# A change to a kernel

A Trainium2 kernel in Tile for eight cores. Each change is traced through the code before it is run; then its result is given, and at the end why.

## The inputs

From the reference program:

~~~python
D_MODEL = 1024
BATCH = 1
SEQ = 512
DEPTH = 1
PLE_DIM = 256
EPS = 1e-6
GLA_HEADS = 4
GLA_DK = D_MODEL // 2 // GLA_HEADS
GLA_DV = D_MODEL // GLA_HEADS
GLA_RANK = 16
GLA_TAU = 16.0
GLA_CHUNK = 64
GLA_QK_W = GLA_HEADS * GLA_DK
GLA_V_W = GLA_HEADS * GLA_DV
ATT_GROUPS = ((128, 1), (512, 4), (2048, 16))
ATT_HEADS_PER_GROUP = 4
ATT_HEAD_DIM = 128
N_ATT_GROUPS = len(ATT_GROUPS)
N_ATT_HEADS = N_ATT_GROUPS * ATT_HEADS_PER_GROUP
ATT_W = ATT_HEADS_PER_GROUP * ATT_HEAD_DIM
ATT_BLOCK = 128
REL_BUCKETS = 32
REL_MAX_DIST = 2048
D_FF = 4 * D_MODEL
NEG_INF = -1e30
SPLIT_SIZES = (GLA_QK_W, GLA_QK_W, GLA_V_W, GLA_V_W, GLA_RANK,
               N_ATT_GROUPS * 3 * ATT_W, 2 * D_MODEL)
IN_COLS = sum(SPLIT_SIZES)
kernel_name = "hybrid_gla_dilated_attn_gated_block"
_drawn_inputs = setup_float32
def setup_float32(seed: int = 0) -> dict:
    key = jax.random.key(0)
    ks = jax.random.split(key, 20)
    def nrm(k, shape, scale):
        return jax.random.normal(k, shape, jnp.float32) * scale
    return {
        "x": nrm(ks[0], (BATCH, SEQ, D_MODEL), 1.0),
        "p": nrm(ks[1], (DEPTH, BATCH, SEQ, PLE_DIM), 1.0),
        "ln1": 1.0 + nrm(ks[2], (DEPTH, D_MODEL), 0.02),
        "w_in": nrm(ks[3], (DEPTH, D_MODEL, IN_COLS), D_MODEL ** -0.5),
        "w_a2": nrm(ks[4], (DEPTH, GLA_RANK, GLA_QK_W), GLA_RANK ** -0.5),
        "b_a": nrm(ks[5], (DEPTH, GLA_QK_W), 0.1),
        "gla_gn": 1.0 + nrm(ks[6], (DEPTH, GLA_V_W), 0.02),
        "w_o_gla": nrm(ks[7], (DEPTH, GLA_V_W, D_MODEL), GLA_V_W ** -0.5),
        "w_o_attn": nrm(ks[8], (DEPTH, ATT_W, D_MODEL), ATT_W ** -0.5),
        "w_out": nrm(ks[9], (DEPTH, D_MODEL, D_MODEL), D_MODEL ** -0.5),
        "ln2": 1.0 + nrm(ks[10], (DEPTH, D_MODEL), 0.02),
        "w_mlp1": nrm(ks[11], (DEPTH, D_MODEL, D_FF), D_MODEL ** -0.5),
        "w_mlp2": nrm(ks[12], (DEPTH, D_FF, D_MODEL), D_FF ** -0.5),
        "ln3": 1.0 + nrm(ks[13], (DEPTH, D_MODEL), 0.02),
        "w_pp": nrm(ks[14], (DEPTH, PLE_DIM, D_MODEL), PLE_DIM ** -0.5),
        "w_pg": nrm(ks[15], (DEPTH, D_MODEL, D_MODEL), D_MODEL ** -0.5),
        "rel_bias": nrm(ks[16], (REL_BUCKETS, N_ATT_HEADS), 0.5),
        "ln_f": 1.0 + nrm(ks[17], (D_MODEL,), 0.02),
    }
def setup_float32(seed=0):
    import zlib
    import numpy as np
    out = dict(_drawn_inputs(seed))
    spreads = {}
    factors = {'ln1': 4.029,
     'b_a': 3.896,
     'gla_gn': 8.0,
     'ln2': 12.282,
     'ln3': 200.0,
     'ln_f': 23.689,
     'rel_bias': 2.988,
     'p': 8.0,
     'w_pp': 8.0,
     'w_pg': 8.0}
    for name, (base, spread) in spreads.items():
        noise = np.random.default_rng([zlib.crc32(name.encode()), seed]).standard_normal(out[name].shape)
        drawn = base * np.exp(spread * noise) if base else spread * noise
        out[name] = __import__('jax').numpy.asarray(drawn.astype(out[name].dtype))
    for name, factor in factors.items():
        out[name] = (out[name] * factor).astype(out[name].dtype)
    return out
def setup_inputs():
    return {k: jnp.asarray(v).astype(jnp.bfloat16) for k, v in setup_float32(0).items()}
~~~

## The kernel

This version passes the check below.

~~~python
from contextlib import ExitStack
import numpy as np
import ml_dtypes
from concourse import mybir, bass
BF = mybir.dt.bfloat16
F32 = mybir.dt.float32
AF = mybir.ActivationFunctionType
ALU = mybir.AluOpType
AX = mybir.AxisListType
EPS = 1e-6
NEG = -1e30
GROUPS = [list(range(8))]
def input_shard_spec():
    c = ("core_a", "core_b", "hbm")
    return {"w_mlp1": (None, None, c), "w_mlp2": (None, c, None)}
def _bucket(n):
    max_exact = 16
    nf = np.maximum(n, 1).astype(np.float32)
    large = max_exact + (np.log(nf / max_exact) / np.log(2048 / max_exact) * 16).astype(np.int32)
    large = np.minimum(large, 31)
    return np.where(n < max_exact, n, large).astype(np.int32)
def _bf(a):
    return np.asarray(a, dtype=np.float32).astype(ml_dtypes.bfloat16)
def _onehot_table():
    oh = np.zeros((33, 3, 384), np.float32)
    m = np.arange(384)
    delta = 255 - m
    for g in range(3):
        if g == 0:
            ok = (delta >= 0) & (delta <= 128)
            dist = np.maximum(delta, 0)
        elif g == 1:
            ok = (delta >= 0) & (delta <= 128)
            dist = np.maximum(delta, 0) * 4
        else:
            ok = (delta >= 0) & (delta <= 127) & (delta % 4 == 0)
            dist = np.maximum(delta, 0) * 4
        b = _bucket(dist)
        for i in range(384):
            if ok[i]:
                oh[b[i], g, i] = 1.0
            else:
                oh[32, g, i] = NEG
    return oh.reshape(33, 3 * 384)
def _perms():
    pm = np.zeros((128, 5, 128), np.float32)
    for r in range(4):
        for mcol in range(128):
            i = mcol % 32
            pm[127 - (4 * i + r), r, mcol] = 1.0
    for mcol in range(128):
        pm[127 - mcol, 4, mcol] = 1.0
    return pm.reshape(128, 640)
def kernel(tc, ins, outs):
    nc = tc.nc
    pid = nc.partition_id()
    h = pid % 4
    c_id = nc.inline_tensor(_bf(np.eye(128, dtype=np.float32)))
    c_pm = nc.inline_tensor(_bf(_perms()))
    c_oh = nc.inline_tensor(_bf(_onehot_table()))
    cm = np.zeros((128, 64), np.float32)
    for a in range(128):
        cm[a, (a % 64):] = 1.0
    c_mask = nc.inline_tensor(_bf(cm))
    SPE = mybir.EngineType.SP
    with tc.sbuf_pool(name="sb", bufs=1) as sb, tc.sbuf_pool(name="wk", bufs=2) as wk, \
            tc.psum_pool(name="ps", bufs=8) as psp, tc.manual_schedule(engines={SPE, mybir.EngineType.Pool, mybir.EngineType.PE}):
        def bank(dt=F32, shape=(128, 512)):
            return psp.tile(list(shape), dt, name="bank", tag="bank")
        class Acc:
            def __init__(self):
                self.first = None
            def mm(self, out, lhsT, rhs, stop=True, **kw):
                i = nc.tensor.matmul(out, lhsT, rhs, start=self.first is None, stop=stop, skip_group_check=True, **kw)
                if self.first is None:
                    self.first = i
                else:
                    tc.add_manual_dep(i.ins, self.first.ins.name,
                                      mybir.DependencyInfo(mybir.DependencyClass.NoSync, mybir.DependencyReason.DATA),
                                      reason="bank start")
                return i
        def after(i, j):
            tc.add_manual_dep(i.ins, j.ins.name,
                              mybir.DependencyInfo(mybir.DependencyClass.NoSync, mybir.DependencyReason.DATA),
                              reason="order")
            return i
        pre_pool = ExitStack()
        pp = pre_pool.enter_context(tc.sbuf_pool(name="pre", bufs=1))
        xt = [pp.tile([128, 1024], BF, name=f"xt{T}") for T in range(4)]
        ident = sb.tile([128, 128], BF, name="ident")
        lnv = sb.tile([32, 128], BF, name="lnv")
        oh = pp.tile([33, 1152], BF, name="oh")
        tab = pp.tile([33, 12], BF, name="tab")
        nc.vector.memset(tab[:], 1.0)
        def load_x(T):
            nc.sync.dma_start(out=xt[T][:], in_=ins["x"][0, 128 * T:128 * T + 128, :])
        def load_ln(i, src):
            nc.sync.dma_start(out=lnv[8 * i:8 * i + 8, :], in_=src.rearrange("(k p) -> k p", p=128))
        load_x(0)
        nc.sync.dma_start(out=ident[:], in_=c_id[:])
        load_ln(0, ins["ln1"][0])
        load_x(1)
        nc.sync.dma_start(out=tab[0:32, :], in_=ins["rel_bias"][:, :])
        nc.sync.dma_start(out=oh[:], in_=c_oh[:])
        load_x(2)
        load_x(3)
        onesb = sb.tile([128, 128], BF, name="onesb")
        nc.vector.memset(onesb[:], 1.0)
        zz = sb.tile([128, 512], BF, name="zz")
        nc.vector.memset(zz[:], 0.0)
        eps = sb.tile([128, 1], F32, name="eps")
        nc.vector.memset(eps[:], EPS)
        ones32 = sb.tile([128, 128], F32, name="ones32")
        nc.vector.memset(ones32[:], 1.0)
        mhalf = sb.tile([128, 4], F32, name="mhalf")
        nc.vector.memset(mhalf[:], -0.5)
        sendO = sb.tile([128, 8, 2, 64], BF, name="sendO")
        sendG = sb.tile([128, 8, 4, 64], BF, name="sendG")
        def warm(n, width=512):
            wb = bank()
            for _ in range(n):
                nc.tensor.matmul(wb[:, 0:width], zz[:, 0:128], zz[:, 0:width], start=True, stop=True)
        tl0 = nc.scalar.preload_act_table_set("natural_log_exp_and_others")
        warm(6)
        ss = sb.tile([128, 4], F32, name="ss")
        rs = sb.tile([128, 4], F32, name="rs")
        hT = pp.tile([128, 8, 512], BF, name="hT")
        identf = sb.tile([128, 128], F32, name="identf")
        lnT = sb.tile([128, 32], F32, name="lnT")
        def square(T, eng):
            junk = pp.tile([128, 1024], BF, name="junk", bufs=2)
            if eng == 0:
                return nc.scalar.activation(out=junk[:], in_=xt[T][:], func=AF.Square, accum_out=ss[:, T:T + 1])
            else:
                return nc.vector.scalar_tensor_tensor(out=junk[:], in0=xt[T][:], scalar=1.0, in1=xt[T][:],
                                               op0=ALU.mult, op1=ALU.mult, accum_out=ss[:, T:T + 1])
        lnp = bank(BF, (128, 32))
        nc.tensor.transpose(lnp[:, 0:8], lnv[0:8, :], ident[0:8, 0:8])
        nc.vector.tensor_copy(out=lnT[:, 0:8], in_=lnp[:, 0:8])
        def half(hb):
            pts = [bank(BF, (128, 4, 256)), bank(BF, (128, 4, 256))]
            for Tl in range(2):
                T = 2 * hb + Tl
                for k in range(8):
                    nc.tensor.transpose(pts[k // 4][:, k % 4, 128 * Tl:128 * Tl + 128], xt[T][:, 128 * k:128 * k + 128], ident[:])
            nc.vector.tensor_tensor(out=hT[:, 0:4, 256 * hb:256 * hb + 256], in0=pts[0][:],
                                    in1=lnT[:, 0:4].unsqueeze(2).broadcast_to([128, 4, 256]), op=ALU.mult)
            for k in range(4):
                ev = nc.scalar.activation(out=hT[:, 4 + k, 256 * hb:256 * hb + 256], in_=pts[1][:, k], func=AF.Copy,
                                          scale=lnT[:, 4 + k:5 + k])
            return ev
        after(square(0, 0), tl0)
        square(1, 1)
        half(0)
        grow = pp.tile([12, 1152], BF, name="grow")
        scr = nc.dram_tensor("scr", [12, 1152], BF)
        sap = scr[:]
        gps = []
        for g in range(3):
            gp = bank(F32, (12, 384))
            nc.tensor.matmul(gp[:], tab[:], oh[:, 384 * g:384 * g + 384], start=True, stop=True)
            gps.append(gp)
        ev = half(1)
        warm(5)
        sqa, sqv = after(square(2, 0), ev), square(3, 1)
        after(nc.scalar.copy(out=grow[:, 0:384], in_=gps[0][:]), sqa)
        after(nc.vector.tensor_copy(out=grow[:, 384:768], in_=gps[1][:]), sqv)
        after(nc.vector.tensor_copy(out=grow[:, 768:1152], in_=gps[2][:]), sqv)
        nc.gpsimd.tensor_copy(out=identf[:], in_=ident[:])
        nc.scalar.activation(out=rs[:], in_=ss[:], func=AF.Ln, scale=1.0 / 1024, bias=eps[:])
        nc.scalar.activation(out=rs[:], in_=rs[:], func=AF.Exp, scale=-0.5)
        rsb = pp.tile([128, 512], F32, name="rsb")
        def spread(vals, name):
            bc = bank(F32, (128, 4, 128))
            for T in range(4):
                dg = wk.tile([128, 128], F32, name=name, tag="dg", bufs=4)
                nc.vector.tensor_scalar(out=dg[:], in0=identf[:], scalar1=vals[:, T:T + 1], scalar2=None, op0=ALU.mult)
                nc.tensor.matmul(bc[:, T], ones32[:], dg[:], start=True, stop=True)
            return bc
        def spread_rs():
            bc = spread(rs, "dgr")
            nc.vector.tensor_copy(out=rsb[:], in_=bc[:].rearrange("p a b -> p (a b)"))
        wi = ins["w_in"][0].rearrange("(k p) n -> p k n", p=128)
        def proj_d(w, c0, width=128):
            ps = bank()
            for k in range(8):
                nc.tensor.matmul(ps[0:width, :], w[:, k, c0:c0 + width], hT[:, k, :], start=k == 0, stop=k == 7)
            return ps
        with tc.If(pid < 4) as cmp:
            with tc.sbuf_pool(name="gla", bufs=1) as ab:
                wa = ab.tile([128, 8, 32], BF, name="wa")
                nc.gpsimd.memset(wa[:], 0.0)
                nc.sync.dma_start(out=wa[:, :, 0:16], in_=wi[:, :, 3072:3088])
                wq = ab.tile([128, 8, 128], BF, name="wq")
                nc.sync.dma_start(out=wq[:], in_=wi[:, :, bass.ds(h * 128, 128)])
                wa2 = ab.tile([128, 128], BF, name="wa2")
                nc.gpsimd.memset(wa2[:], 0.0)
                for j in range(4):
                    nc.sync.dma_start(out=wa2[32 * j:32 * j + 16, :], in_=ins["w_a2"][0][:, bass.ds(h * 128, 128)])
                wk_ = ab.tile([128, 8, 128], BF, name="wkk")
                nc.sync.dma_start(out=wk_[:], in_=wi[:, :, bass.ds(h * 128 + 512, 128)])
                ba = ab.tile([128, 1], BF, name="ba")
                nc.gpsimd.dma_start(out=ba[:], in_=ins["b_a"][0][bass.ds(h * 128, 128)].unsqueeze(1))
                cmask = ab.tile([128, 64], BF, name="cmask")
                nc.sync.dma_start(out=cmask[:], in_=c_mask[:])
                wv = ab.tile([128, 8, 256], BF, name="wv")
                nc.sync.dma_start(out=wv[:], in_=wi[:, :, bass.ds(h * 256 + 1024, 256)])
                wr = ab.tile([128, 8, 256], BF, name="wr")
                nc.sync.dma_start(out=wr[:], in_=wi[:, :, bass.ds(h * 256 + 2048, 256)])
                gn = ab.tile([128, 2], BF, name="gn")
                nc.gpsimd.dma_start(out=gn[:], in_=ins["gla_gn"][0][bass.ds(h * 256, 256)].rearrange("(s p) -> p s", p=128))
                wg = []
                for i in range(2):
                    t = ab.tile([128, 8, 256], BF, name=f"wg{i}")
                    nc.sync.dma_start(out=t[:], in_=wi[:, :, bass.ds(h * 512 + (7696 + 256 * i), 256)])
                    wg.append(t)
                baf = ab.tile([128, 1], F32, name="baf")
                nc.gpsimd.tensor_copy(out=baf[:], in_=ba[:])
                gnh = ab.tile([128, 2], F32, name="gnh")
                nc.gpsimd.tensor_scalar(out=gnh[:], in0=gn[:], scalar1=0.5, scalar2=1.0, op0=ALU.mult, op1=ALU.mult)
                seg = ab.tile([128, 512], F32, name="seg")
                nc.gpsimd.memset(seg[:], 1.0)
                nc.gpsimd.memset(seg[:, ::64], 0.0)
                ATs = ab.tile([128, 4, 128], BF, name="ATs")
                nc.gpsimd.memset(ATs[:], 0.0)
                koP = ab.tile([128, 2, 4, 128], BF, name="koP")
                nc.gpsimd.memset(koP[:], 0.0)
                psa = bank()
                for k in range(8):
                    j = k % 4
                    nc.tensor.matmul(psa[32 * j:32 * j + 32, :], wa[:, k], hT[:, k, :], start=k < 4, stop=k >= 4, tile_position=(0, 32 * j))
                psq = proj_d(wq, 0)
                spread_rs()
                haT = ab.tile([128, 512], BF, name="haT")
                nc.vector.tensor_tensor(out=haT[:], in0=psa[:], in1=rsb[:], op=ALU.mult)
                psk = proj_d(wk_, 0)
                zp = bank()
                nc.tensor.matmul(zp[:], wa2[:], haT[:], start=True, stop=True)
                t1 = ab.tile([128, 512], F32, name="t1")
                nc.scalar.activation(out=t1[:], in_=zp[:], func=AF.Abs, bias=baf[:])
                mn = ab.tile([128, 512], F32, name="mn")
                nc.vector.tensor_scalar(out=mn[:], in0=zp[:], scalar1=baf[:], scalar2=0.0, op0=ALU.add, op1=ALU.min)
                nc.scalar.activation(out=t1[:], in_=t1[:], func=AF.Exp, scale=-1.0)
                nc.scalar.activation(out=t1[:], in_=t1[:], func=AF.Ln, bias=1.0)
                qn = ab.tile([128, 512], F32, name="qn")
                nc.vector.scalar_tensor_tensor(out=qn[:], in0=psq[:], scalar=128 ** -0.5, in1=rsb[:], op0=ALU.mult, op1=ALU.mult)
                nc.vector.tensor_tensor(out=mn[:], in0=mn[:], in1=t1[:], op=ALU.subtract)
                B = ab.tile([128, 512], F32, name="B")
                nc.vector.tensor_tensor_scan(B[:], seg[:], mn[:], 0.0, ALU.mult, ALU.add)
                Bv = B[:].rearrange("p (n c) -> p n c", c=64)
                eb = ab.tile([128, 512], F32, name="eb")
                nc.scalar.activation(out=eb[:], in_=B[:], func=AF.Exp, scale=1.0 / 16)
                enb = ab.tile([128, 512], F32, name="enb")
                nc.scalar.activation(out=enb[:], in_=B[:], func=AF.Exp, scale=-1.0 / 16)
                eo = ab.tile([128, 512], F32, name="eo")
                nc.gpsimd.tensor_tensor(out=eo[:].rearrange("p (n c) -> p n c", c=64),
                                        in0=Bv[:, :, 63:64].broadcast_to([128, 8, 64]), in1=Bv, op=ALU.subtract)
                lexp = nc.scalar.activation(out=eo[:], in_=eo[:], func=AF.Exp, scale=1.0 / 16)
                ebv = eb[:].rearrange("p (n c) -> p n c", c=64)
                kn = ab.tile([128, 512], F32, name="kn")
                nc.vector.tensor_tensor(out=kn[:], in0=psk[:], in1=rsb[:], op=ALU.mult)
                qd = ab.tile([128, 512], BF, name="qd")
                nc.vector.tensor_tensor(out=qd[:], in0=qn[:], in1=eb[:], op=ALU.mult)
                kin = ab.tile([128, 512], BF, name="kin")
                nc.vector.tensor_tensor(out=kin[:], in0=kn[:], in1=enb[:], op=ALU.mult)
                kou = ab.tile([128, 512], BF, name="kou")
                nc.vector.tensor_tensor(out=kou[:], in0=kn[:], in1=eo[:], op=ALU.mult)
                v = ab.tile([128, 4, 256], BF, name="v")
                for T2 in range(2):
                    ps = bank(F32, (128, 2, 256))
                    acc = Acc()
                    for j in range(2):
                        T = 2 * T2 + j
                        for k in range(8):
                            acc.mm(ps[:, j], hT[:, k, 128 * T:128 * T + 128], wv[:, k, :], stop=k == 7)
                    for j in range(2):
                        T = 2 * T2 + j
                        nc.scalar.activation(out=v[:, T], in_=ps[:, j], func=AF.Copy, scale=rs[:, T:T + 1])
                def gate(i):
                    ps = proj_d(wg[i // 2], 128 * (i % 2))
                    gt = ab.tile([128, 512], F32, name="gt", bufs=2)
                    nc.vector.tensor_tensor(out=gt[:], in0=ps[:], in1=rsb[:], op=ALU.mult)
                    nc.scalar.activation(out=sendG[:, :, i, :], in_=gt[:].rearrange("p (r t) -> p r t", t=64), func=AF.Tanh, scale=0.5)
                sg = []
                def rproj(s):
                    ps = proj_d(wr, 128 * s)
                    rr = ab.tile([128, 512], F32, name=f"rr{s}")
                    nc.vector.tensor_tensor(out=rr[:], in0=ps[:], in1=rsb[:], op=ALU.mult)
                    th = ab.tile([128, 512], F32, name=f"th{s}")
                    after(nc.scalar.activation(out=th[:], in_=rr[:], func=AF.Tanh, scale=0.5), lexp)
                    t = ab.tile([128, 512], F32, name=f"sg{s}")
                    nc.vector.scalar_tensor_tensor(out=t[:], in0=th[:], scalar=1.0, in1=rr[:], op0=ALU.add, op1=ALU.mult)
                    sg.append(t)
                rproj(0)
                rproj(1)
                AT = bank(F32, (128, 4, 64))
                accs = [Acc(), Acc()]
                for n in range(8):
                    pr, T = n % 2, n // 2
                    accs[pr].mm(AT[64 * pr:64 * pr + 64, T], kin[:, 64 * n:64 * n + 64], qd[:, 64 * n:64 * n + 64])
                kop = bank(BF, (128, 4, 128))
                for T in range(4):
                    nc.tensor.transpose(kop[:, T], kou[:, 128 * T:128 * T + 128], ident[:])
                for pr in range(2):
                    q0 = 64 * pr
                    nc.vector.tensor_copy(out=koP[q0:q0 + 64, pr], in_=kop[q0:q0 + 64])
                for pr in range(2):
                    q0 = 64 * pr
                    nc.vector.tensor_tensor(out=ATs[q0:q0 + 64, :, q0:q0 + 64], in0=AT[q0:q0 + 64],
                                            in1=cmask[q0:q0 + 64].unsqueeze(1).broadcast_to([64, 4, 64]), op=ALU.mult)
                gate(0)
                Sf = None
                Sb = []
                for n in range(7):
                    pr, T = n % 2, n // 2
                    if n % 2 == 0:
                        up2 = bank(F32, (128, 2, 256))
                        acc = Acc()
                    up = up2[:, n % 2]
                    acc.mm(up, koP[:, pr, T], v[:, T])
                    s_new = ab.tile([128, 256], F32, name=f"S{n}")
                    if n == 0:
                        nc.vector.tensor_copy(out=s_new[:], in_=up)
                    else:
                        nc.vector.scalar_tensor_tensor(out=s_new[:], in0=Sf[:], scalar=ebv[:, n, 63:64], in1=up,
                                                       op0=ALU.mult, op1=ALU.add)
                    Sf = s_new
                    s_b = ab.tile([128, 256], BF, name=f"Sb{n}")
                    nc.gpsimd.tensor_copy(out=s_b[:], in_=s_new[:])
                    Sb.append(s_b)
                gate(1)
                oT = [bank(), bank()]
                accs = [Acc(), Acc()]
                for T in range(4):
                    for s in range(2):
                        accs[s].mm(oT[s][:, 128 * T:128 * T + 128], v[:, T, 128 * s:128 * s + 128], ATs[:, T])
                for n in range(1, 8):
                    for s in range(2):
                        accs[s].mm(oT[s][:, 64 * n:64 * n + 64], Sb[n - 1][:, 128 * s:128 * s + 128],
                                   qd[:, 64 * n:64 * n + 64])
                sq = []
                for s in range(2):
                    t = ab.tile([128, 512], BF, name=f"sq{s}")
                    nc.scalar.activation(out=t[:], in_=oT[s][:], func=AF.Square)
                    sq.append(t)
                o1 = []
                for s in range(2):
                    t = ab.tile([128, 512], F32, name=f"o1{s}")
                    nc.vector.scalar_tensor_tensor(out=t[:], in0=oT[s][:], scalar=gnh[:, s:s + 1], in1=sg[s][:], op0=ALU.mult, op1=ALU.mult)
                    o1.append(t)
                gate(2)
                sqp = bank(F32, (128, 4))
                acc = Acc()
                for T in range(4):
                    for s in range(2):
                        acc.mm(sqp[:, T:T + 1], sq[s][:, 128 * T:128 * T + 128], onesb[:, 0:1], stop=s == 1)
                ro = ab.tile([128, 4], F32, name="ro")
                nc.vector.tensor_scalar(out=ro[:], in0=sqp[:], scalar1=1.0 / 256, scalar2=EPS, op0=ALU.mult, op1=ALU.add)
                nc.gpsimd.tensor_tensor(out=ro[:], in0=ro[:], in1=mhalf[:], op=ALU.pow)
                bc = spread(ro, "dgo")
                for s in range(2):
                    nc.vector.tensor_tensor(out=sendO[:, :, s, :], in0=o1[s][:].rearrange("p (r t) -> p r t", t=64),
                                            in1=bc[:].rearrange("p a b -> p (a b)").rearrange("p (r t) -> p r t", t=64), op=ALU.mult)
                gate(3)
        with cmp.Else():
            with tc.sbuf_pool(name="att", bufs=1) as ab:
                wp = {}
                R = ab.tile([128, 512], BF, name="R")
                pm = ab.tile([128, 640], BF, name="pm")
                wv12 = ab.tile([128, 8, 2, 128], BF, name="wv12")
                order = [(0, 0), (0, 1), (1, 0), (1, 1), (2, 0), (2, 1), (0, 2), (1, 2), (2, 2)]
                for n_, (g, j) in enumerate(order):
                    src = wi[:, :, bass.ds(h * 128 + (3088 + g * 1536 + j * 512), 128)]
                    if j == 2 and g > 0:
                        nc.sync.dma_start(out=wv12[:, :, g - 1, :], in_=src)
                    else:
                        t = ab.tile([128, 8, 128], BF, name=f"w{g}{j}")
                        nc.sync.dma_start(out=t[:], in_=src)
                        wp[g, j] = t
                    if n_ == 3:
                        nc.sync.dma_start(out=scr[:], in_=grow[:])
                    if n_ == 3:
                        nc.sync.dma_start(out=pm[:], in_=c_pm[:])
                        for g in range(3):
                            wd = 256 if g == 0 else 128
                            c0 = 0 if g == 0 else 128 + 128 * g
                            nc.sync.dma_start(out=R[:, c0:c0 + wd],
                                              in_=bass.AP(tensor=sap.tensor, offset=h * 1152 + (g * 4 * 1152 + 384 * g + (128 if g else 0)),
                                                          ap=[[1, 128], [1, wd]]))
                nc.gpsimd.memset(sendO[:], 0.0)
                nc.gpsimd.memset(sendG[:], 0.0)
                negr = ab.tile([1, 128], BF, name="negr")
                nc.vector.memset(negr[:], NEG)
                ind0 = ab.tile([1, 128], BF, name="ind0")
                nc.vector.memset(ind0[:], 0.0)
                nc.vector.memset(ind0[:, 0:32], 1.0)
                qT, kT = {}, {}
                pre = {(0, j): proj_d(wp[0, j], 0) for j in range(2)}
                spread_rs()
                for g in range(3):
                    for j in range(2):
                        ps = pre[g, j] if (g, j) in pre else proj_d(wp[g, j], 0)
                        t = ab.tile([128, 512], BF, name=f"p{g}{j}")
                        if j == 0:
                            nc.vector.scalar_tensor_tensor(out=t[:], in0=ps[:], scalar=128 ** -0.5, in1=rsb[:], op0=ALU.mult, op1=ALU.mult)
                            qT[g] = t
                        else:
                            nc.vector.tensor_tensor(out=t[:], in0=ps[:], in1=rsb[:], op=ALU.mult)
                            kT[g] = t
                rsrp = bank(F32, (128, 4))
                for r in range(4):
                    nc.tensor.matmul(rsrp[:, r:r + 1], rsb[0:1, r::4], ones32[0:1, 0:1], start=True, stop=True)
                rsr = ab.tile([128, 4], F32, name="rsr")
                nc.vector.tensor_copy(out=rsr[:], in_=rsrp[:])
                PT = ab.tile([128, 4, 4, 128], BF, name="PT")
                negm = ab.tile([128, 4], F32, name="negm")
                Z = ab.tile([128, 4], F32, name="Z")
                Ps = []
                def scores(r):
                    S = bank()
                    accs = Acc()
                    accs.mm(S[:, 0:256], pm[:, 128 * r:128 + 128 * r], R[:, 0:256], stop=False)
                    accs.mm(S[:, 256:512], pm[:, 512:640], R[:, 256:512], stop=False)
                    accs.mm(S[:, 0:128], ind0[:], negr[:], stop=False)
                    for g in (1, 2):
                        c0 = 128 + 128 * g
                        accs.mm(S[:, c0:c0 + 128], qT[g][:, r::4], kT[g][:, r::4])
                    for b in range(4):
                        lq = qT[0][:, 128 * b + r:128 * b + 128:4]
                        k0 = max(0, 128 * (b - 1))
                        c0 = 128 if b == 0 else 0
                        accs.mm(S[32 * b:32 * b + 32, c0:256], lq, kT[0][:, k0:128 * b + 128],
                            tile_position=(0, 32 * b))
                    nc.vector.reduce_max(negm[:, r:r + 1], S[:], axis=AX.X, negate=True)
                    P = ab.tile([128, 512], BF, name="P", tag="P", bufs=4)
                    nc.scalar.activation(out=P[:], in_=S[:], func=AF.Exp, bias=negm[:, r:r + 1], accum_out=Z[:, r:r + 1])
                    Ps.append(P)
                def ptrans(r):
                    ptp = bank(BF, (128, 4, 128))
                    for c in range(4):
                        nc.tensor.transpose(ptp[:, c], Ps[r][:, 128 * c:128 * c + 128], ident[:])
                    if r % 2 == 0:
                        nc.vector.tensor_copy(out=PT[:, :, r, :], in_=ptp[:])
                    else:
                        nc.scalar.copy(out=PT[:, :, r, :], in_=ptp[:])
                V0 = ab.tile([128, 4, 128], BF, name="V0")
                V12 = ab.tile([128, 4, 2, 128], BF, name="V12")
                scores(0)
                scores(1)
                v0p = bank(F32, (128, 4, 128))
                acc = Acc()
                for T in range(4):
                    for k in range(8):
                        acc.mm(v0p[:, T], hT[:, k, 128 * T:128 * T + 128], wp[0, 2][:, k], stop=k == 7)
                nc.vector.tensor_tensor(out=V0[:], in0=v0p[:], in1=rs[:].unsqueeze(2).broadcast_to([128, 4, 128]), op=ALU.mult)
                scores(2)
                scores(3)
                ptrans(0)
                ptrans(1)
                rz = ab.tile([128, 4], F32, name="rz")
                for q in range(2):
                    vp = bank(F32, (128, 2, 256))
                    acc = Acc()
                    for j in range(2):
                        for k in range(8):
                            acc.mm(vp[:, j], hT[:, k, 2 * q + j::4], wv12[:, k].rearrange("p a b -> p (a b)"), stop=k == 7)
                    nc.vector.tensor_tensor(out=V12[:, 2 * q:2 * q + 2].rearrange("p j a b -> p j (a b)"), in0=vp[:],
                                            in1=rsr[:, 2 * q:2 * q + 2].unsqueeze(2).broadcast_to([128, 2, 256]), op=ALU.mult)
                    if q == 0:
                        ptrans(2)
                        ptrans(3)
                        nc.vector.reciprocal(rz[:], Z[:])
                rzp = spread(rz, "dgz")
                rzb = ab.tile([128, 4, 128], F32, name="rzb")
                nc.scalar.copy(out=rzb[:], in_=rzp[:])
                O = bank(F32, (128, 4, 128))
                acco = Acc()
                for b in range(4):
                    sl = slice(32 * b, 32 * b + 32)
                    if b > 0:
                        acco.mm(O[:, :, sl], V0[:, b - 1], PT[:, 0, :, sl], stop=False)
                    acco.mm(O[:, :, sl], V0[:, b], PT[:, 1, :, sl], stop=False)
                for r in range(4):
                    acco.mm(O[:, r], V12[:, r, 0], PT[:, 2, r], stop=False)
                    acco.mm(O[:, r], V12[:, r, 1], PT[:, 3, r], stop=True)
                for r in range(4):
                    nc.vector.tensor_tensor(out=sendO[:, :, 0, r::4], in0=O[:, r].rearrange("p (s i) -> p s i", s=8),
                                            in1=rzb[:, r].rearrange("p (s i) -> p s i", s=8), op=ALU.mult)
        def wtile(name, shape):
            return sb.tile(shape, BF, name=name)
        def load(t, src, a0, a1, step=2):
            for a in range(a0, a1, step):
                nc.sync.dma_start(out=t[:, a:a + step], in_=src[:, a:a + step])
        def rows(nm):
            return ins[nm][0].rearrange("(k p) n -> p k n", p=128)
        wog, woa, wout = wtile("wog", [128, 8, 1024]), wtile("woa", [128, 4, 1024]), wtile("wout", [128, 8, 1024])
        w1, w2 = wtile("w1", [128, 8, 512]), wtile("w2", [128, 4, 1024])
        wpg, wpp = wtile("wpg", [128, 8, 1024]), wtile("wpp", [128, 2, 1024])
        xo = sb.tile([64, 1024], BF, name="xo")
        po = sb.tile([64, 256], BF, name="po")
        nc.sync.dma_start(out=xo[:], in_=ins["x"][0][bass.ds(pid * 64, 64), :])
        nc.sync.dma_start(out=po[:], in_=ins["p"][0, 0][bass.ds(pid * 64, 64), :])
        load_ln(1, ins["ln2"][0])
        load_ln(2, ins["ln3"][0])
        load_ln(3, ins["ln_f"])
        load(woa, rows("w_o_attn"), 0, 4)
        load(wog, rows("w_o_gla"), 0, 8)
        load(wout, rows("w_out"), 0, 8)
        pre_pool.close()
        with tc.sbuf_pool(name="late", bufs=1, reuse_waits="tile") as lt:
            lnp2 = bank(BF, (128, 32))
            nc.tensor.transpose(lnp2[:], lnv[:], ident[0:32, 0:32])
            nc.vector.tensor_copy(out=lnT[:, 8:32], in_=lnp2[:, 8:32])
            ln2h = sb.tile([128, 8], F32, name="ln2h")
            nc.gpsimd.tensor_scalar(out=ln2h[:], in0=lnT[:, 8:16], scalar1=0.5, scalar2=1.0, op0=ALU.mult, op1=ALU.mult)
            xop = bank(BF, (128, 8, 64))
            for k in range(8):
                nc.tensor.transpose(xop[:, k], xo[:, 128 * k:128 * k + 128], ident[0:64, 0:64])
            xoT = lt.tile([128, 8, 64], BF, name="xoT")
            nc.vector.tensor_copy(out=xoT[:], in_=xop[:])
            xol = lt.tile([128, 8, 64], F32, name="xol")
            nc.gpsimd.tensor_tensor(out=xol[:], in0=xoT[:], in1=lnT[:, 8:16].unsqueeze(2).broadcast_to([128, 8, 64]), op=ALU.mult)
            pop = bank(BF, (128, 2, 64))
            for k in range(2):
                nc.tensor.transpose(pop[:, k], po[:, 128 * k:128 * k + 128], ident[0:64, 0:64])
            poT = lt.tile([128, 2, 64], BF, name="poT")
            nc.vector.tensor_copy(out=poT[:], in_=pop[:])
            recvG = lt.tile([128, 8, 4, 64], BF, name="recvG")
            recvO = lt.tile([128, 8, 2, 64], BF, name="recvO")
            with tc.collective(replica_groups=GROUPS, shared_outs=[recvG[:], recvO[:]], sems=2) as cc:
                n0 = cc.remote_dma_broadcast_einops(recvO[:], sendO[:], remote_sem=cc.sems[0], rearrange="R p S s t -> S p R s t")
                n1 = cc.remote_dma_broadcast_einops(recvG[:], sendG[:], remote_sem=cc.sems[1], rearrange="R p S s t -> S p R s t")
                warm(10)
                cc.wait_inc(cc.sems[0], n0, acquire=[recvO[:]])
                cc.wait_inc(cc.sems[1], n1, acquire=[recvG[:]])
            nc.vector.tensor_copy(out=w1[0:1, 0, 0:1], in_=recvO[0:1, 0, 0, 0:1])
            load(w1, rows("w_mlp1"), 0, 8, 4)
            load(wpg, rows("w_pg"), 0, 4)
            yg, ya = bank(F32, (128, 8, 64)), bank(F32, (128, 8, 64))
            mixT = lt.tile([128, 8, 64], BF, name="mixT")
            accg, acca = Acc(), Acc()
            rGv = recvG[:].rearrange("p r s t -> p (r s) t")
            for q in range(2):
                for m in range(4 * q, 4 * q + 4):
                    for k in range(4):
                        acca.mm(ya[:, m], woa[:, k, 128 * m:128 * m + 128], recvO[:, 4 + k, 0], stop=k == 3)
                for m in range(4 * q, 4 * q + 4):
                    for k in range(8):
                        accg.mm(yg[:, m], wog[:, k, 128 * m:128 * m + 128], recvO[:, k // 2, k % 2], stop=k == 7)
                sl = slice(4 * q, 4 * q + 4)
                tb = lt.tile([128, 4, 64], F32, name="tb", bufs=2)
                nc.vector.scalar_tensor_tensor(out=tb[:], in0=rGv[:, 8 + 4 * q:12 + 4 * q], scalar=1.0, in1=ya[:, sl], op0=ALU.add, op1=ALU.mult)
                ta = lt.tile([128, 4, 64], F32, name="ta", bufs=2)
                nc.vector.scalar_tensor_tensor(out=ta[:], in0=rGv[:, 4 * q:4 * q + 4], scalar=1.0, in1=yg[:, sl], op0=ALU.add, op1=ALU.mult)
                nc.vector.tensor_tensor(out=mixT[:, sl], in0=ta[:], in1=tb[:], op=ALU.add)
            x1T = lt.tile([128, 8, 64], F32, name="x1T")
            sendX, recvX = [], []
            for q in range(2):
                sendX.append(lt.tile([128, 4, 64], BF, name=f"sendX{q}"))
                recvX.append(lt.tile([128, 8, 4, 64], BF, name=f"recvX{q}"))
            x1p = [bank(F32, (128, 4, 64)), bank(F32, (128, 4, 64))]
            accx = [Acc(), Acc()]
            with tc.collective(replica_groups=GROUPS, shared_outs=[recvX[0][:], recvX[1][:]], sems=2) as cc:
                ni = []
                for kh in range(2):
                    for q in range(2):
                        for m in range(4):
                            mm = 4 * q + m
                            for k in range(4 * kh, 4 * kh + 4):
                                accx[q].mm(x1p[q][:, m], wout[:, k, 128 * mm:128 * mm + 128], mixT[:, k], stop=k == 7)
                        if kh == 1:
                            for m in range(4):
                                mm = 4 * q + m
                                nc.vector.scalar_tensor_tensor(out=sendX[q][:, m], in0=x1p[q][:, m], scalar=ln2h[:, mm:mm + 1],
                                                               in1=xol[:, mm], op0=ALU.mult, op1=ALU.add)
                            ni.append(cc.remote_dma_broadcast_einops(recvX[q][:], sendX[q][:], remote_sem=cc.sems[q], repeat="R p k t -> S p R k t"))
                for q in range(2):
                    sl = slice(4 * q, 4 * q + 4)
                    nc.vector.scalar_tensor_tensor(out=x1T[:, sl], in0=x1p[q][:], scalar=0.5, in1=xoT[:, sl], op0=ALU.mult, op1=ALU.add)
                for q in range(2):
                    cc.wait_inc(cc.sems[q], ni[q], acquire=[recvX[q][:]])
            nc.vector.tensor_copy(out=w2[0:1, 0, 0:1], in_=recvX[1][0:1, 0, 0, 0:1])
            load(w2, rows("w_mlp2"), 0, 4)
            load(wpg, rows("w_pg"), 4, 8)
            load(wpp, rows("w_pp"), 0, 2)
            warm(9)
            def mean_sq(sq, name):
                sp = bank(F32, (128, 64))
                for m in range(8):
                    nc.tensor.matmul(sp[:], onesb[:], sq[:, m], start=m == 0, stop=m == 7)
                return sp
            aT = lt.tile([128, 4, 512], BF, name="aT")
            zb = [bank() for _ in range(4)]
            for q in range(2):
                if q == 1:
                    sq1 = lt.tile([128, 8, 64], BF, name="sq1")
                    nc.scalar.activation(out=sq1[:], in_=x1T[:], func=AF.Square)
                    sp2 = mean_sq(sq1, "sp2")
                    r2 = lt.tile([128, 64], F32, name="r2")
                    nc.vector.tensor_scalar(out=r2[:], in0=sp2[:], scalar1=1.0 / 1024, scalar2=EPS, op0=ALU.mult, op1=ALU.add)
                    nc.vector.reciprocal(r2[:], r2[:])
                    r2l = lt.tile([128, 8, 64], F32, name="r2l")
                    x1l = lt.tile([128, 8, 64], F32, name="x1l")
                    ln3b = lnT[:, 16:24].unsqueeze(2).broadcast_to([128, 8, 64])
                    nc.gpsimd.tensor_tensor(out=r2l[:], in0=r2[:].unsqueeze(1).broadcast_to([128, 8, 64]), in1=ln3b, op=ALU.mult)
                    nc.gpsimd.tensor_tensor(out=x1l[:], in0=x1T[:], in1=ln3b, op=ALU.mult)
                for f in range(4):
                    for k in range(4):
                        nc.tensor.matmul(zb[f][:].rearrange("p (r t) -> p r t", t=64), w1[:, 4 * q + k, 128 * f:128 * f + 128],
                                         recvX[q][:, :, k, :], start=(q == 0 and k == 0), stop=(q == 1 and k == 3))
            for f in range(4):
                rl = lt.tile([128, 512], F32, name="rl", bufs=2)
                nc.scalar.activation(out=rl[:], in_=zb[f][:], func=AF.Relu)
                nc.vector.scalar_tensor_tensor(out=aT[:, f], in0=zb[f][:], scalar=0.0, in1=rl[:], op0=ALU.max, op1=ALU.mult)
            chunks = [(0, 4), (4, 6), (6, 8)]
            sendM = [lt.tile([128, 8, b - a, 64], BF, name=f"sendM{a}") for a, b in chunks]
            recvM = [lt.tile([128, 8, b - a, 64], BF, name=f"recvM{a}") for a, b in chunks]
            with tc.collective(replica_groups=GROUPS, shared_outs=[t[:] for t in recvM], sems=len(chunks)) as cc:
                ni = []
                mp = {}
                for c, (a, b) in enumerate(chunks):
                    if c == 0:
                        for m in range(4):
                            mp[m] = bank()
                        for f in range(4):
                            for m in range(4):
                                nc.tensor.matmul(mp[m][:], w2[:, f, 128 * m:128 * m + 128], aT[:, f], start=f == 0, stop=f == 3)
                    for m in range(a, b):
                        if m >= 4:
                            mp[m] = bank()
                            for f in range(4):
                                nc.tensor.matmul(mp[m][:], w2[:, f, 128 * m:128 * m + 128], aT[:, f], start=f == 0, stop=f == 3)
                        src = mp[m][:].rearrange("p (s t) -> p s t", t=64)
                        if m % 2 == 0:
                            nc.scalar.copy(out=sendM[c][:, :, m - a, :], in_=src)
                        else:
                            nc.vector.tensor_copy(out=sendM[c][:, :, m - a, :], in_=src)
                    ni.append(cc.remote_dma_broadcast_einops(recvM[c][:], sendM[c][:], remote_sem=cc.sems[c], rearrange="R p S m t -> S p R m t"))
                for c in range(len(chunks)):
                    cc.wait_inc(cc.sems[c], ni[c], acquire=[recvM[c][:]])
            ppp = bank(F32, (128, 8, 64))
            acc = Acc()
            for m in range(8):
                for k in range(2):
                    acc.mm(ppp[:, m], wpp[:, k, 128 * m:128 * m + 128], poT[:, k], stop=k == 1)
            pph = lt.tile([128, 8, 64], F32, name="pph")
            tl1 = after(nc.scalar.preload_act_table_set("natural_log_exp_and_others"),
                        nc.scalar.mul(out=pph[:], in_=ppp[:], mul=0.5))
            x2l = lt.tile([128, 8, 64], BF, name="x2l")
            x2 = lt.tile([128, 8, 64], F32, name="x2")
            U = [bank(F32, (128, 4, 64)), bank(F32, (128, 4, 64))]
            accu = [Acc(), Acc()]
            sq2 = lt.tile([128, 8, 64], BF, name="sq2")
            sp3 = bank(F32, (128, 64))
            sms = {}
            def total(c):
                a, b = chunks[c]
                sms[c] = bank(F32, (128, b - a, 64))
                for R_ in range(8):
                    nc.tensor.matmul(sms[c][:], ident[:], recvM[c][:, R_], start=R_ == 0, stop=R_ == 7)
            def residual(c):
                a, b = chunks[c]
                sm = sms[c]
                tl = lt.tile([128, b - a, 64], F32, name=f"tl{c}")
                nc.vector.tensor_tensor(out=tl[:], in0=sm[:], in1=r2l[:, a:b], op=ALU.mult)
                nc.vector.tensor_tensor(out=x2l[:, a:b], in0=tl[:], in1=x1l[:, a:b], op=ALU.add)
                tf = lt.tile([128, b - a, 64], F32, name=f"tf{c}")
                nc.vector.tensor_tensor(out=tf[:], in0=sm[:], in1=r2[:].unsqueeze(1).broadcast_to([128, b - a, 64]), op=ALU.mult)
                nc.vector.tensor_tensor(out=x2[:, a:b], in0=tf[:], in1=x1T[:, a:b], op=ALU.add)
                nc.scalar.activation(out=sq2[:, a:b], in_=x2[:, a:b], func=AF.Square)
            def gate_cols(c):
                a, b = chunks[c]
                for q in range(2):
                    for m in range(4):
                        mm = 4 * q + m
                        for k in range(a, b):
                            accu[q].mm(U[q][:, m], wpg[:, k, 128 * mm:128 * mm + 128], x2l[:, k], stop=k == 7)
            def sums(c):
                a, b = chunks[c]
                for m in range(a, b):
                    nc.tensor.matmul(sp3[:], onesb[:], sq2[:, m], start=m == 0, stop=m == 7)
            total(0)
            residual(0)
            total(1)
            residual(1)
            gate_cols(0)
            total(2)
            residual(2)
            sums(0)
            gate_cols(1)
            sums(1)
            gate_cols(2)
            sums(2)
            r3 = lt.tile([128, 64], F32, name="r3")
            after(nc.scalar.activation(out=r3[:], in_=sp3[:], func=AF.Ln, scale=1.0 / 1024, bias=eps[:]), tl1)
            tl2 = after(nc.scalar.preload_act_table_set("exp_and_others"),
                        nc.scalar.activation(out=r3[:], in_=r3[:], func=AF.Exp, scale=-0.5))
            x3 = lt.tile([128, 8, 64], F32, name="x3")
            x3l = lt.tile([128, 8, 64], BF, name="x3l")
            sq3 = lt.tile([128, 8, 64], BF, name="sq3")
            xk = [bank(BF, (64, 512)), bank(BF, (64, 512))]
            sp4 = bank(F32, (64, 1))
            ths = []
            for q in range(2):
                sl = slice(4 * q, 4 * q + 4)
                ug = lt.tile([128, 4, 64], F32, name="ug", bufs=2)
                nc.vector.tensor_tensor(out=ug[:], in0=U[q][:], in1=r3[:].unsqueeze(1).broadcast_to([128, 4, 64]), op=ALU.mult)
                th = lt.tile([128, 4, 64], F32, name="thf", bufs=2)
                tl3 = after(nc.scalar.activation(out=th[:], in_=ug[:], func=AF.Tanh, scale=0.5), tl2)
                ths.append(th)
            tl4 = after(nc.scalar.preload_act_table_set("natural_log_exp_and_others"), tl3)
            for q in range(2):
                sl = slice(4 * q, 4 * q + 4)
                gp = lt.tile([128, 4, 64], F32, name="gpf", bufs=2)
                nc.vector.scalar_tensor_tensor(out=gp[:], in0=ths[q][:], scalar=1.0, in1=pph[:, sl], op0=ALU.add, op1=ALU.mult)
                nc.vector.tensor_tensor(out=x3[:, sl], in0=gp[:], in1=x2[:, sl], op=ALU.add)
                nc.scalar.activation(out=sq3[:, sl], in_=x3[:, sl], func=AF.Square)
                nc.vector.tensor_tensor(out=x3l[:, sl], in0=x3[:, sl], in1=lnT[:, 24 + 4 * q:28 + 4 * q].unsqueeze(2).broadcast_to([128, 4, 64]), op=ALU.mult)
            for q in range(2):
                for m in range(4):
                    nc.tensor.transpose(xk[q][:, 128 * m:128 * m + 128], x3l[:, 4 * q + m], ident[:])
            for m in range(8):
                nc.tensor.matmul(sp4[:], sq3[:, m], onesb[:, 0:1], start=m == 0, stop=m == 7)
            rf = lt.tile([64, 1], F32, name="rf")
            after(nc.scalar.activation(out=rf[:], in_=sp4[:], func=AF.Ln, scale=1.0 / 1024, bias=eps[0:64]), tl4)
            nc.scalar.activation(out=rf[:], in_=rf[:], func=AF.Exp, scale=-0.5)
            sendF = [lt.tile([64, 512], BF, name=f"sendF{q}") for q in range(2)]
            fin = [lt.tile([64, 8, 512], BF, name=f"fin{q}") for q in range(2)]
            with tc.collective(replica_groups=GROUPS, shared_outs=[fin[0][:], fin[1][:]], sems=2) as cc:
                nc.vector.tensor_scalar(out=sendF[0][:], in0=xk[0][:], scalar1=rf[:], scalar2=None, op0=ALU.mult)
                nc.scalar.activation(out=sendF[1][:], in_=xk[1][:], func=AF.Copy, scale=rf[:])
                ni = []
                for q in range(2):
                    ni.append(cc.remote_dma_broadcast_einops(fin[q][:], sendF[q][:], remote_sem=cc.sems[q], repeat="R p c -> S p R c"))
                for q in range(2):
                    cc.wait_inc(cc.sems[q], ni[q], acquire=[fin[q][:]])
            for hf in range(2):
                nc.sync.dma_start(out=outs[0][0][:, 512 * hf:512 * hf + 512].rearrange("(r q) c -> q r c", q=64),
                                  in_=fin[hf][:])
~~~

## The check

Each version is built for the chip and then run in the instruction-level simulator with its race detector on. The run must end, and the outputs must be finite and agree with the reference within bounds. A version can fail by a data race, a semaphore race, a deadlock, NaN or inf, wrong values, a read of memory that it has not written, or a refusal by the build. The simulator fills memory that was never written with NaN and refuses most reads of bytes that still belong to an earlier tile. Tile gives a tile its slot at its first write; tiles of one tag take their slots in the order in which the code first writes them, while other ready work may be reordered; a deadlock over slots is found when the kernel is built. The race detector takes semaphore waits and drains, with what follows from them, as order. Queue order serves between TensorE's matmuls and transposes, except in the row-tile case below; on another engine it does not order a compute instruction's write after an earlier compute instruction's read, whatever the distance. It also counts as data races, when nothing orders them, two engines on one PSUM bank and 32-partition quadrant, reads included; two matmuls from different row tiles of one tiling mode into one bank and quadrant; and two Pool instructions in which different Q7 cores both read or both write the same 16 partitions, the cores being counted from each operand's start partition. A wait on an engine's compute instruction covers its earlier compute instructions. Most reads of SBUF or PSUM bytes last written under another tensor's name are refused, padding included.

## Change 1, to the kernel above

~~~diff
--- before.py
+++ after.py
@@ -152,23 +152,13 @@
         after(square(0, 0), tl0)
         square(1, 1)
         half(0)
-        grow = pp.tile([12, 1152], BF, name="grow")
-        scr = nc.dram_tensor("scr", [12, 1152], BF)
-        sap = scr[:]
-        gps = []
-        for g in range(3):
-            gp = bank(F32, (12, 384))
-            nc.tensor.matmul(gp[:], tab[:], oh[:, 384 * g:384 * g + 384], start=True, stop=True)
-            gps.append(gp)
+        negr = sb.tile([1, 128], BF, name="negr")
+        nc.vector.memset(negr[:], NEG)
+        ind0 = sb.tile([1, 128], BF, name="ind0")
+        nc.vector.memset(ind0[:], 0.0)
+        nc.vector.memset(ind0[:, 0:32], 1.0)
         ev = half(1)
         warm(5)
-        sqa, sqv = after(square(2, 0), ev), square(3, 1)
-        after(nc.scalar.copy(out=grow[:, 0:384], in_=gps[0][:]), sqa)
-        after(nc.vector.tensor_copy(out=grow[:, 384:768], in_=gps[1][:]), sqv)
-        after(nc.vector.tensor_copy(out=grow[:, 768:1152], in_=gps[2][:]), sqv)
-        nc.gpsimd.tensor_copy(out=identf[:], in_=ident[:])
-        nc.scalar.activation(out=rs[:], in_=ss[:], func=AF.Ln, scale=1.0 / 1024, bias=eps[:])
-        nc.scalar.activation(out=rs[:], in_=rs[:], func=AF.Exp, scale=-0.5)
         rsb = pp.tile([128, 512], F32, name="rsb")
         def spread(vals, name):
             bc = bank(F32, (128, 4, 128))
@@ -177,6 +167,12 @@
                 nc.vector.tensor_scalar(out=dg[:], in0=identf[:], scalar1=vals[:, T:T + 1], scalar2=None, op0=ALU.mult)
                 nc.tensor.matmul(bc[:, T], ones32[:], dg[:], start=True, stop=True)
             return bc
+        def statistics():
+            sqa, sqv = after(square(2, 0), ev), square(3, 1)
+            nc.scalar.activation(out=rs[:], in_=ss[:], func=AF.Ln, scale=1.0 / 1024, bias=eps[:])
+            nc.scalar.activation(out=rs[:], in_=rs[:], func=AF.Exp, scale=-0.5)
+            return sqa, sqv
+        nc.gpsimd.tensor_copy(out=identf[:], in_=ident[:])
         def spread_rs():
             bc = spread(rs, "dgr")
             nc.vector.tensor_copy(out=rsb[:], in_=bc[:].rearrange("p a b -> p (a b)"))
@@ -225,6 +221,7 @@
                 nc.gpsimd.memset(ATs[:], 0.0)
                 koP = ab.tile([128, 2, 4, 128], BF, name="koP")
                 nc.gpsimd.memset(koP[:], 0.0)
+                statistics()
                 psa = bank()
                 for k in range(8):
                     j = k % 4
@@ -364,38 +361,45 @@
                 gate(3)
         with cmp.Else():
             with tc.sbuf_pool(name="att", bufs=1) as ab:
+                hold = ab.tile([1, 8], F32, name="hold")
+                nc.vector.memset(hold[:], 0.0)
+                grow = ab.tile([12, 1152], BF, name="grow")
+                scr = nc.dram_tensor("scr", [12, 1152], BF)
+                sap = scr[:]
                 wp = {}
                 R = ab.tile([128, 512], BF, name="R")
                 pm = ab.tile([128, 640], BF, name="pm")
                 wv12 = ab.tile([128, 8, 2, 128], BF, name="wv12")
                 order = [(0, 0), (0, 1), (1, 0), (1, 1), (2, 0), (2, 1), (0, 2), (1, 2), (2, 2)]
-                for n_, (g, j) in enumerate(order):
-                    src = wi[:, :, bass.ds(h * 128 + (3088 + g * 1536 + j * 512), 128)]
-                    if j == 2 and g > 0:
-                        nc.sync.dma_start(out=wv12[:, :, g - 1, :], in_=src)
-                    else:
-                        t = ab.tile([128, 8, 128], BF, name=f"w{g}{j}")
-                        nc.sync.dma_start(out=t[:], in_=src)
-                        wp[g, j] = t
-                    if n_ == 3:
-                        nc.sync.dma_start(out=scr[:], in_=grow[:])
-                    if n_ == 3:
-                        nc.sync.dma_start(out=pm[:], in_=c_pm[:])
-                        for g in range(3):
-                            wd = 256 if g == 0 else 128
-                            c0 = 0 if g == 0 else 128 + 128 * g
-                            nc.sync.dma_start(out=R[:, c0:c0 + wd],
-                                              in_=bass.AP(tensor=sap.tensor, offset=h * 1152 + (g * 4 * 1152 + 384 * g + (128 if g else 0)),
-                                                          ap=[[1, 128], [1, wd]]))
+                def load_w(n0, n1):
+                    for g, j in order[n0:n1]:
+                        src = wi[:, :, bass.ds(h * 128 + (3088 + g * 1536 + j * 512), 128)]
+                        if j == 2 and g > 0:
+                            nc.sync.dma_start(out=wv12[:, :, g - 1, :], in_=src)
+                        else:
+                            t = ab.tile([128, 8, 128], BF, name=f"w{g}{j}")
+                            nc.sync.dma_start(out=t[:], in_=src)
+                            wp[g, j] = t
+                load_w(0, 4)
                 nc.gpsimd.memset(sendO[:], 0.0)
                 nc.gpsimd.memset(sendG[:], 0.0)
-                negr = ab.tile([1, 128], BF, name="negr")
-                nc.vector.memset(negr[:], NEG)
-                ind0 = ab.tile([1, 128], BF, name="ind0")
-                nc.vector.memset(ind0[:], 0.0)
-                nc.vector.memset(ind0[:, 0:32], 1.0)
                 qT, kT = {}, {}
                 pre = {(0, j): proj_d(wp[0, j], 0) for j in range(2)}
+                sqa, sqv = statistics()
+                for g in range(3):
+                    gp = bank(F32, (12, 384))
+                    nc.tensor.matmul(gp[:], tab[:], oh[:, 384 * g:384 * g + 384], start=True, stop=True)
+                    nc.vector.tensor_copy(out=grow[:, 384 * g:384 * g + 384], in_=gp[:])
+                nc.sync.dma_start(out=scr[:], in_=grow[:])
+                load_w(4, 6)
+                nc.sync.dma_start(out=pm[:], in_=c_pm[:])
+                for g in range(3):
+                    wd = 256 if g == 0 else 128
+                    c0 = 0 if g == 0 else 128 + 128 * g
+                    nc.sync.dma_start(out=R[:, c0:c0 + wd],
+                                      in_=bass.AP(tensor=sap.tensor, offset=h * 1152 + (g * 4 * 1152 + 384 * g + (128 if g else 0)),
+                                                  ap=[[1, 128], [1, wd]]))
+                load_w(6, 9)
                 spread_rs()
                 for g in range(3):
                     for j in range(2):
~~~

### Trace

1. Hunks in order.
 - Hunk 1: `grow`, `scr`, `sap` and the three `gp` matmuls leave the outer block. `negr` and `ind0` move from `att` to pool `sb`. `square(2)`, `square(3)` and the two `rs` activations leave this place, with the three copies into `grow`.
 - Hunk 2: `statistics()` is defined over `ss`, `rs`, `junk` and `ev`. The `identf` copy on Pool stays outside the branches.
 - Hunk 3: the GLA branch calls `statistics()` before `psa`.
 - Hunk 4: the Else branch gains `hold`, `grow`, `scr`, `load_w` and `statistics()`. Three `gp` banks are copied by VectorE alone, and the SP order becomes w0-w3, scr, w4-w5, pm, R, w6-w8.

2. Names at trace time. `statistics` uses `ev`, assigned by `ev = half(1)` before the definition. `spread` uses `identf`, whose Pool copy is traced before the If. `load_w` fills `wp` by mutation: (0,0) to (1,1) from `load_w(0, 4)`, (2,0) and (2,1) from `load_w(4, 6)`, and (0,2), (1,2), (2,2) from `load_w(6, 9)`. That makes nine loads, of which seven are in `wp` and two in `wv12`. `pre` uses only (0,0) and (0,1), so no key is missing.

3. Does each branch write `rs` before reading it? In GLA, `statistics()` stands before `spread_rs()` and before `scale=rs[:, T:T + 1]`. In Else it stands before `spread_rs()` and the V0 product. Columns 0 and 1 of `ss` come from `square(0, 0)` and `square(1, 1)` outside, columns 2 and 3 from `statistics()`. All four are filled before `Ln` on every core. `rs` is now first written inside a branch, and again in the other. The outer-pool tiles `rsb`, `sendO` and `sendG` have that same form, and each core runs just one of the two writers.

4. `junk`, two slots. Square 0 takes the first and square 1 the second. Inside a branch square 2 takes the first and square 3 the second. Both new writers have the same engine as the previous owner (ScalarE, VectorE), and Tile tracks these writes after writes. Nobody reads `junk`.

5. The manual edge `after(square(2, 0), ev)` now runs from an instruction in a branch to one in the block before it. Can it form a cycle? Both are ScalarE instructions, and `ev` is issued before either branch starts, so the edge points backwards and is met by issue order. `ev` does not depend on the branch. How the builder stores an edge across a block boundary is not shown in the printed lines; a small risk remains.

6. `negr` and `ind0`. Both are written by VectorE before the If: `memset(negr[:], NEG)`, then `ind0` 0.0 over 128 columns and 1.0 over columns 0 to 31. The matmul `accs.mm(S[:, 0:128], ind0[:], negr[:], stop=False)` reads the same names. `sb` stays open, so the bytes survive. The values are as before.

7. The bias table. `tab` rows 0-31 come from `rel_bias` and row 32 stays 1.0 from the memset. `oh` is [33,1152]. For g=0, 1, 2 the matmul writes [12,384] fp32, 1536 bytes, within one 2 KiB bank. VectorE copies it to `grow` columns 0-383, 384-767 and 768-1151. PSUM read by VectorE and a bf16 write to SBUF are legal. All 1152 columns on 12 partitions are filled before `dma_start(out=scr[:], in_=grow[:])`.
 R reads begin at h*1152 + 0, h*1152 + 4608+384+128 and h*1152 + 9216+768+128. The offsets are those of the removed lines, so every row `4g+h` matches.

8. Is `scr` read before its write lands? Both DMAs are issued from SP. The Trainium skill, on DMA, says that sharing a queue does not order a dependent read; the completion semaphore does. Tile generates that wait from its access tracking of `scr`: the write still goes through `scr[:]`, the reads still name `sap.tensor`, and both are now in one block in write-then-read order. Two weight loads and `pm` between them change nothing in the dependency.

9. Deadlock through the fixed orders of SP and PE? SP: four weight loads, which wait for nothing from the branch, then scr, which waits for three VectorE copies. Those wait for the three `gp` matmuls. PE reaches them after `proj_d(wp[0,0])` and `proj_d(wp[0,1])`, whose weights are the first two SP loads. `oh` and `tab` are loaded before the If. The weights held behind scr, (2,0) onwards, are used by PE only after `gp`. The chain ends; no instruction before scr needs a later SP load.

10. PSUM slots, eight. Before the If: `warm`, `lnp`, two for `half(0)`, two for `half(1)`, `warm`, seven in all, each with its last accessor traced. In Else: two `pre` banks stay live until `qT[0]` and `kT[0]`, three `gp` banks are freed by their copies, and one `bc` is freed by `rsb`. At most 2+3+1=6 are live. None waits for a later bank. In GLA `psa` and `psq` are live with `bc`: three. Reuse across engines waits for the last reader, so no bank is met by two engines at once.

11. Space. `pp` loses `grow`, 2304 bytes; `sb` gains 512 for two [1,128] bf16 tiles. GLA, the larger branch, shrinks by 1792. `att` gains 2304+32 and loses 512 while standing far below GLA, which holds nineteen 2 KiB fp32 tiles. `late` begins 512 bytes higher; its tiles and `sb` together come to roughly 187 KiB against 208. No sum is near the limit.

12. `hold` is written by VectorE and never read. Its 32 bytes have their own tile, so it alters no result.

13. Removed readers outside the branches. `oh` and `tab` used to be read by PE on all cores; now cores 0-3 load them and never read them. Later `late` may take these bytes, after `pre_pool.close()`. Can a late write race with the load of `oh` on those cores? The release of a tile depends on all its accessors, the DMA write included, and not only on the PE read. Besides, SP then issues more than a dozen GLA loads whose consumers wait on the DMA semaphores cumulatively, before the work that precedes `late`. How clocks are joined after an If is not printed, but `hT` and `rsb` also depend on it. `xt[2]` and `xt[3]`, now last read inside both branches, are released in the way `hT` is.

14. Activation tables. `Square`, `Ln` and `Exp` in the branch are followed by `Abs`, `Exp`, `Ln` in GLA and `Exp` in Else. Loads are placed before any activation that needs one, and no preload edge is broken: `tl0` is held before square 0.

15. Weighing. No certain fault was met. The riskiest new access is the reuse of `oh` and `tab` bytes on cores where nobody reads them, closed by the release depending on every accessor of the tile. The second is the manual edge across the block boundary, which points backwards on one engine. The scr chain is closed by the order `load_w(0, 4)`, `pre`, `gp`, scr. The forecast is a pass with the same values, with some residual risk in the builder's handling of branches.

Verdict before the run: it passes the check (chance of passing: 79 in 100).

### Result

The version passed the check.

## Why change 1 passed

A near version read memory that it had not written, or went out of bounds:

~~~text
concourse.bass_interp.WorkerFailure: Worker process crashed during simulation: 5 (exit code 1), 6 (exit code 1), 7 (exit code 1), 8 (exit code 1)
Worker 5 raised RuntimeError: Attempt to read data for sbuf tensor grow_585 (id: 100) accessed memory that's uninitialized
(The other workers' errors are in this exception's `raised`, and on stderr.)
~~~

From that version to this one (the hunks that bear on the fault; one other is left out):

~~~diff
--- before.py
+++ after.py
@@ -372,22 +372,14 @@
                 wv12 = ab.tile([128, 8, 2, 128], BF, name="wv12")
                 order = [(0, 0), (0, 1), (1, 0), (1, 1), (2, 0), (2, 1), (0, 2), (1, 2), (2, 2)]
-                for n_, (g, j) in enumerate(order):
-                    src = wi[:, :, bass.ds(h * 128 + (3088 + g * 1536 + j * 512), 128)]
-                    if j == 2 and g > 0:
-                        nc.sync.dma_start(out=wv12[:, :, g - 1, :], in_=src)
-                    else:
-                        t = ab.tile([128, 8, 128], BF, name=f"w{g}{j}")
-                        nc.sync.dma_start(out=t[:], in_=src)
-                        wp[g, j] = t
-                    if n_ == 3:
-                        nc.sync.dma_start(out=scr[:], in_=grow[:])
-                    if n_ == 3:
-                        nc.sync.dma_start(out=pm[:], in_=c_pm[:])
-                        for g in range(3):
-                            wd = 256 if g == 0 else 128
-                            c0 = 0 if g == 0 else 128 + 128 * g
-                            nc.sync.dma_start(out=R[:, c0:c0 + wd],
-                                              in_=bass.AP(tensor=sap.tensor, offset=h * 1152 + (g * 4 * 1152 + 384 * g + (128 if g else 0)),
-                                                          ap=[[1, 128], [1, wd]]))
+                def load_w(n0, n1):
+                    for g, j in order[n0:n1]:
+                        src = wi[:, :, bass.ds(h * 128 + (3088 + g * 1536 + j * 512), 128)]
+                        if j == 2 and g > 0:
+                            nc.sync.dma_start(out=wv12[:, :, g - 1, :], in_=src)
+                        else:
+                            t = ab.tile([128, 8, 128], BF, name=f"w{g}{j}")
+                            nc.sync.dma_start(out=t[:], in_=src)
+                            wp[g, j] = t
+                load_w(0, 4)
                 nc.gpsimd.memset(sendO[:], 0.0)
                 nc.gpsimd.memset(sendG[:], 0.0)
~~~

The easiest place to break is the bias table's path. `grow` is now filled inside the Else arm, by three VectorE copies that each follow a `gp` matmul. The line that keeps it right is `nc.sync.dma_start(out=scr[:], in_=grow[:])`, which stands after the loop holding `nc.vector.tensor_copy(out=grow[:, 384 * g:384 * g + 384], in_=gp[:])`. All 1152 columns are therefore written in program order before the DMA reads them, and Tile turns that order into waits. The three R loads follow the `scr` write in the same way.

The near version left the `scr` DMA inside the weight loop at `if n_ == 3:`, ahead of the copies. Tile makes a read of an SBUF tile like `grow` wait only for writes of it traced earlier, so the read waited for none of the copies. Its message names `grow_585` as uninitialized. The workers listed are 5 to 8; if they are numbered from 1, they are likely the four cores that take Else, since `pid < 4` sends the others to GLA. The deciding rules are the message's refusal of unwritten bytes and Tile's tracking by traced order.

The split into `load_w(0, 4)`, `load_w(4, 6)` and `load_w(6, 9)` still gives SP the weights that `pre` needs before it meets the wait for `grow`.

On a chip. No chip run of this version is shown, and a pass in the simulator leaves that open.

The trace in hindsight. The forecast was right. Step 7 decided it (all 1152 columns of `grow` are filled before the DMA), with steps 8 and 9 for the `scr` reads and the SP and PE orders.

Step 10 holds: the banks before the If are 1 + 1 + 2 + 2 + 1 = 7, and "2+3+1=6" is a ceiling on the live banks up to `spread_rs()` in Else.

Step 13 is false in one count: "SP then issues more than a dozen GLA loads". The GLA branch issues exactly twelve on SP (`wa`, `wq`, four for `wa2`, `wk_`, `cmask`, `wv`, `wr` and two for `wg`); `ba` and `gn` are issued from Pool. Its remark that the consumers wait "cumulatively" is not needed, because the release depends on the load of `oh` itself. Step 11's "roughly 187 KiB" has the wrong unit: the printed tiles of `sb`, `wk` and `late` come to about 187,000 bytes, or 183 KiB, which is still under 208. Steps 5 and 13 rested on builder behaviour that is not printed; the pass settles for the simulator the edge across the block boundary and the reuse of `oh` and `tab` bytes.

To carry over. When a tile's producer is moved later, into a branch, check that every DMA reading the tile moved behind it in program order, since Tile makes such a read wait only for a write already traced; then check that a fixed-order queue holds nothing behind that wait which the producer needs.
